# A change to a kernel

A Trainium2 kernel in Tile for eight cores. Each change is traced through the code before it is run; then its result is given, and at the end why.

## The inputs

From the reference program:

~~~python
D_MODEL = 2048
BATCH = 1
SEQ = 1024
DEPTH = 1
MIX_WIDTH = D_MODEL
DA_HEADS = 8
DA_HEAD_DIM = 64
DA_WIDTH = DA_HEADS * 2 * DA_HEAD_DIM
GDN_HEADS = 8
GDN_HEAD_DIM = 128
GDN_WIDTH = GDN_HEADS * GDN_HEAD_DIM
CONV_K = 4
GDN_CHUNK = 64
Q_BLOCK = 128
REL_BUCKETS = 32
REL_MAX_DIST = 128
RMS_EPS = 1e-6
NEG_INF = -1e30
IN_COLS = 4 * DA_WIDTH + 4 * GDN_WIDTH + 2 * GDN_HEADS
kernel_name = "hymba_diffattn_gdn_hybrid"
_drawn_inputs = setup_float32
def setup_float32(seed: int = 0) -> dict:
    key = jax.random.key(0)
    ks = jax.random.split(key, 16)
    f32 = jnp.float32
    x = jax.random.normal(ks[0], (BATCH, SEQ, D_MODEL), f32)
    norm_w = 1.0 + 0.02 * jax.random.normal(ks[1], (DEPTH, D_MODEL), f32)
    w_in = jax.random.normal(ks[2], (DEPTH, D_MODEL, IN_COLS), f32) * (D_MODEL ** -0.5)
    w_out = jax.random.normal(ks[3], (DEPTH, MIX_WIDTH, D_MODEL), f32) * (MIX_WIDTH ** -0.5)
    lambda_q1 = 0.1 * jax.random.normal(ks[4], (DEPTH, DA_HEAD_DIM), f32)
    lambda_k1 = 0.1 * jax.random.normal(ks[5], (DEPTH, DA_HEAD_DIM), f32)
    lambda_q2 = 0.1 * jax.random.normal(ks[6], (DEPTH, DA_HEAD_DIM), f32)
    lambda_k2 = 0.1 * jax.random.normal(ks[7], (DEPTH, DA_HEAD_DIM), f32)
    da_subln_w = 1.0 + 0.02 * jax.random.normal(ks[8], (DEPTH, 2 * DA_HEAD_DIM), f32)
    rel_bias = 0.5 * jax.random.normal(ks[9], (REL_BUCKETS, DA_HEADS), f32)
    conv_w = jax.random.normal(ks[10], (DEPTH, CONV_K, 3 * GDN_WIDTH), f32) * (CONV_K ** -0.5)
    a_log = jnp.log(jax.random.uniform(ks[11], (DEPTH, GDN_HEADS), f32, 1.0, 16.0))
    dt_bias = 0.1 * jax.random.normal(ks[12], (DEPTH, GDN_HEADS), f32)
    gdn_norm_w = 1.0 + 0.02 * jax.random.normal(ks[13], (DEPTH, GDN_HEAD_DIM), f32)
    final_norm_w = 1.0 + 0.02 * jax.random.normal(ks[14], (D_MODEL,), f32)
    return {"x": x, "norm_w": norm_w, "w_in": w_in, "w_out": w_out,
            "lambda_q1": lambda_q1, "lambda_k1": lambda_k1, "lambda_q2": lambda_q2, "lambda_k2": lambda_k2,
            "da_subln_w": da_subln_w, "rel_bias": rel_bias, "conv_w": conv_w, "a_log": a_log,
            "dt_bias": dt_bias, "gdn_norm_w": gdn_norm_w, "final_norm_w": final_norm_w}
def setup_float32(seed=0):
    import zlib
    import numpy as np
    out = dict(_drawn_inputs(seed))
    spreads = {}
    factors = {'norm_w': 3.085,
     'lambda_k1': 5.876,
     'lambda_q2': 6.25,
     'da_subln_w': 8.0,
     'dt_bias': 8.0,
     'gdn_norm_w': 8.0,
     'final_norm_w': 2.785}
    for name, (base, spread) in spreads.items():
        noise = np.random.default_rng([zlib.crc32(name.encode()), seed]).standard_normal(out[name].shape)
        drawn = base * np.exp(spread * noise) if base else spread * noise
        out[name] = __import__('jax').numpy.asarray(drawn.astype(out[name].dtype))
    for name, factor in factors.items():
        out[name] = (out[name] * factor).astype(out[name].dtype)
    return out
def setup_inputs():
    return {k: jnp.asarray(v).astype(jnp.bfloat16) for k, v in setup_float32(0).items()}
~~~

## The kernel

This version passes the check below.

~~~python
import math
import numpy as np
import ml_dtypes
import concourse.bass as bass
import concourse.tile as tile
from concourse import mybir
BF = mybir.dt.bfloat16
F32 = mybir.dt.float32
ALU = mybir.AluOpType
ACT = mybir.ActivationFunctionType
AX = mybir.AxisListType
T = 1024
D = 2048
KT = 16
NB = 8
EPS = 1e-6
LAMBDA_INIT = 0.8 - 0.6 * math.exp(-0.3 * 0)
CORES = ("core_a", "core_b", "hbm")
GROUPS = [list(range(8))]
NXP = 4
PIECES = [(0, 1), (2, 3), (4, 5), (6,), (7,)]
MASKED = -1e30
def input_shard_spec():
    return {
        "w_out": (None, None, CORES),
        "rel_bias": (None, CORES),
        "a_log": (None, CORES),
        "dt_bias": (None, CORES),
        "final_norm_w": (CORES,),
    }
def _bucket(n):
    n = np.maximum(n, 0)
    large = 16 + (np.log(np.maximum(n, 16).astype(np.float32) / np.float32(16)) / np.float32(math.log(128 / 16)) * np.float32(16)).astype(np.int32)
    large = np.minimum(large, 31)
    return np.where(n < 16, n, large)
def _consts():
    p = np.arange(128)
    ident = np.eye(128, dtype=np.float32)
    upper = (p[:, None] <= p[None, :]).astype(np.float32)
    masks = [((p[:, None] // 16 == p[None, :] // 16) & (p[:, None] > p[None, :]))]
    for b in (16, 32, 64):
        masks.append((p[:, None] // (2 * b) == p[None, :] // (2 * b)) & (p[:, None] // b > p[None, :] // b))
    causal = np.where(p[:, None] >= p[None, :], 0.0, MASKED)
    place = np.zeros((128, 2, 192), np.float32)
    place[p, p // 64, 64 + p % 64] = 1.0
    place = place.reshape(128, 384)
    f = np.concatenate([ident, np.ones((128, 128)), upper, causal], axis=1).astype(np.float32)
    b = np.concatenate([ident, np.ones((128, 128)), place, ident[::-1]] + [m for m in masks] + [m.T for m in masks], axis=1).astype(ml_dtypes.bfloat16)
    m = np.arange(1152)
    dist = 1023 - m
    oh = np.zeros((33, 1152), np.float32)
    bk = _bucket(dist)
    ok = dist >= 0
    oh[bk[ok], m[ok]] = 1.0
    oh[32, m[~ok]] = 1.0
    return f, b, oh.astype(ml_dtypes.bfloat16)
def kernel(tc, ins, outs):
    nc = tc.nc
    x = ins["x"][0, :, :]
    w_in = ins["w_in"][0, :, :]
    w_out = ins["w_out"][0, :, :]
    out = outs[0][0, :, :]
    cf_np, cb_np, oh_np = _consts()
    cf_d = nc.inline_tensor(cf_np, name="cf_const")
    cb_d = nc.inline_tensor(cb_np, name="cb_const")
    oh_d = nc.inline_tensor(oh_np, name="oh_const")
    rb_d = nc.dram_tensor("rb_scratch", [1, 1152], BF)
    pid = nc.partition_id()
    import contextlib
    es = contextlib.ExitStack()
    with es:
        const = es.enter_context(tc.sbuf_pool(name="const", bufs=1))
        big = es.enter_context(tc.sbuf_pool(name="big", bufs=1))
        wk = es.enter_context(tc.sbuf_pool(name="wk", bufs=2))
        psum = es.enter_context(tc.psum_pool(name="psum", bufs=2))
        ees = contextlib.ExitStack()
        early = ees.enter_context(tc.sbuf_pool(name="early", bufs=1))
        wv = w_in[:, 0:8192].rearrange("(k p) (s c) -> p k s c", p=128, s=8)
        wg = early.tile([128, KT, 3, 128], BF, name="wg")
        wqk = big.tile([128, KT, 2, 128], BF, name="wqk", tag="wqk")
        wx = big.tile([128, KT, 3, 128], BF, name="wx")
        wab = early.tile([128, KT, 16], BF, name="wab")
        xg0 = [big.tile([128, 8, 4, 64], BF, name=f"xg0{j}", tag=f"xg0{j}") for j in range(NXP)]
        xg1 = [big.tile([128, 8, 8, 64], BF, name=f"xg1{j}") for j in range(2)]
        xo = early.tile([128, D], BF, name="xo")
        xTo = early.tile([128, 2, KT, 64], BF, name="xTo")
        def xsl(kt, h, r0, r1):
            if h:
                return xg1[kt // 8][:, r0:r1, kt % 8, :]
            return xg0[kt // 4][:, r0:r1, kt % 4, :]
        def xrhs(kt, h):
            return xsl(kt, h, 0, 8)
        def wsec(dst, s0, s1, d0, k0, k1):
            for s in range(s0, s1):
                nc.sync.dma_start(out=dst[:, k0:k1, d0 + s - s0, :], in_=wv[:, k0:k1, s, bass.ds(pid * 128, 128)])
        cb = const.tile([128, 11 * 128 + 384], BF, name="cb")
        ident = cb[:, 0:128]
        onesb = cb[:, 128:256]
        place = cb[:, 256:640].rearrange("p (h c) -> p h c", h=2)
        flip = cb[:, 640:768]
        masks = [cb[:, 768 + i * 128:896 + i * 128] for i in range(4)]
        masksT = [cb[:, 1280 + i * 128:1408 + i * 128] for i in range(4)]
        cf = const.tile([128, 512], F32, name="cf")
        identf, onesf, upperf, causal = (cf[:, i * 128:(i + 1) * 128] for i in range(4))
        vrow = const.tile([32, 128], BF, name="vrow")
        nc.vector.memset(vrow[:], 0.0)
        for h in range(2):
            nc.sync.dma_start(out=xo[h * 64:(h + 1) * 64, :], in_=x[bass.ds(pid * 64 + h * 512, 64), :])
        nc.scalar.dma_start(out=cb[:, 0:128], in_=cb_d[:, 0:128])
        nc.scalar.dma_start(out=vrow[0:16, :], in_=ins["norm_w"][0, :].rearrange("(k p) -> k p", p=128))
        wsec(wg, 4, 7, 0, 0, 4)
        nc.scalar.dma_start(out=wab[:], in_=w_in[:, 8192:8208].rearrange("(k p) c -> p k c", p=128))
        nc.scalar.dma_start(out=vrow[16:28, :], in_=ins["conv_w"][0, :, :].rearrange("j (s c) -> (j s) c", c=1024)[:, bass.ds(pid * 128, 128)])
        nc.scalar.dma_start(out=vrow[28:29, :], in_=ins["da_subln_w"][:, :])
        nc.scalar.dma_start(out=vrow[29:30, :], in_=ins["gdn_norm_w"][:, :])
        ad = const.tile([128, 2], BF, name="ad")
        nc.scalar.dma_start(out=ad[:, 0:1], in_=ins["a_log"][:, :].to_broadcast([128, 1]))
        nc.scalar.dma_start(out=ad[:, 1:2], in_=ins["dt_bias"][:, :].to_broadcast([128, 1]))
        neghalf = const.tile([128, 16], F32, name="neghalf")
        nc.gpsimd.memset(neghalf[:], -0.5)
        sqo = big.tile([128, KT, 2, 128], BF, name="sqo", tag="wqk")
        rown = const.tile([128, 4], F32, name="rown")
        nc.scalar.activation(sqo[:, 0:8, :, :].rearrange("p a b c -> p (a b c)"), xo[:], ACT.Square, accum_out=rown[:, 0:1])
        nc.gpsimd.tensor_scalar(rown[:, 1:2], rown[:, 0:1], 1.0 / D, EPS, ALU.mult, ALU.add)
        nc.gpsimd.tensor_tensor(rown[:, 2:3], rown[:, 1:2], neghalf[:, 0:1], ALU.pow)
        wsec(wg, 4, 7, 0, 4, 8)
        nc.sync.dma_start(out=cb[:, 128:640], in_=cb_d[:, 128:640])
        nc.sync.dma_start(out=cf[:, 0:256], in_=cf_d[:, 0:256])
        wsec(wg, 4, 7, 0, 8, 12)
        wsec(wg, 4, 7, 0, 12, 16)
        nc.sync.dma_start(out=cf[:, 256:], in_=cf_d[:, 256:])
        nc.sync.dma_start(out=cb[:, 640:], in_=cb_d[:, 640:])
        lamv = const.tile([128, 4, 64], BF, name="lamv")
        for i, n in enumerate(("lambda_q1", "lambda_k1", "lambda_q2", "lambda_k2")):
            nc.sync.dma_start(out=lamv[:, i, :], in_=ins[n][0:1, :].to_broadcast([128, 64]))
        fw = const.tile([128, 256], BF, name="fw")
        nc.sync.dma_start(out=fw[:], in_=ins["final_norm_w"][:].unsqueeze(0).to_broadcast([128, 256]))
        rbt = const.tile([33, 1], BF, name="rbt")
        nc.vector.memset(rbt[:], MASKED)
        nc.sync.dma_start(out=rbt[0:32, :], in_=ins["rel_bias"][:, :])
        oht = early.tile([33, 1152], BF, name="oht")
        nc.sync.dma_start(out=oht[:], in_=oh_d[:, :])
        pe_order = tc.manual_schedule(engines={mybir.EngineType.PE})
        pe_order.__enter__()
        vt = const.tile([128, 32], F32, name="vt")
        vt_ps = psum.tile([128, 16], BF, name="vt_ps", tag="sc")
        nc.tensor.transpose(vt_ps[:], vrow[0:16, :], ident[0:16, 0:16])
        nc.vector.tensor_copy(vt[:, 0:16], vt_ps[:])
        arecv = const.tile([128, 8, 6], BF, name="arecv")
        asend = const.tile([128, 8, 6], BF, name="asend")
        def own(k0):
            tp = psum.tile([128, 4, 128], BF, name="tpo", tag="sc")
            for k in range(4):
                nc.tensor.transpose(tp[:, k, :], xo[:, (k0 + k) * 128:(k0 + k + 1) * 128], ident)
            nc.vector.tensor_tensor(xTo[:, :, k0:k0 + 4, :], tp[:].rearrange("p k (h t) -> p h k t", h=2), vt[:, k0:k0 + 4].unsqueeze(1).unsqueeze(3).to_broadcast([128, 2, 4, 64]), ALU.mult)
        acc = [[None] * 3, [None] * 3]
        def p1(h, s, kt):
            if kt == 0:
                acc[h][s] = psum.tile([128, 512], F32, name="acc", tag="gd1" if (h, s) in ((0, 2), (1, 1)) else "pj")
            nc.tensor.matmul(acc[h][s][:].rearrange("p (a b) -> p a b", b=64), lhsT=wg[:, kt, s, :], rhs=xrhs(kt, h), start=kt == 0, stop=kt == KT - 1)
        with tc.collective(replica_groups=GROUPS, shared_outs=[t[:] for t in xg0 + xg1] + [arecv[:]], sems=NXP + 3) as cc:
            for j in range(NXP):
                own(4 * j)
                inc = cc.remote_dma_broadcast_einops(xg0[j][:], xTo[:, 0, 4 * j:4 * j + 4, :], remote_sem=cc.sems[j], repeat="R p k t -> S p R k t")
                cc.wait_inc(cc.sems[j], inc, acquire=[xg0[j][:]])
            vt_ps2 = psum.tile([128, 32], BF, name="vt_ps2", tag="sc")
            nc.tensor.transpose(vt_ps2[:], vrow[:], ident[0:32, 0:32])
            nc.vector.tensor_copy(vt[:, 16:32], vt_ps2[:, 16:32])
            nc.vector.tensor_scalar(vt[:, 28:29], vt[:, 28:29], 1.0 - LAMBDA_INIT, None, ALU.mult)
            abo_ps = psum.tile([128, 16], F32, name="abo_ps", tag="gd0")
            for kt in range(KT):
                for h in range(2):
                    nc.tensor.matmul(abo_ps[h * 64:h * 64 + 64, :], lhsT=xTo[:, h, kt, :], rhs=wab[:, kt, :], start=kt == 0, stop=kt == KT - 1)
            abo = const.tile([128, 8, 3], F32, name="abo")
            nc.vector.tensor_scalar(abo[:, :, 0:2], abo_ps[:].rearrange("p (j h) -> p h j", j=2), rown[:, 2:3], None, ALU.mult)
            nc.vector.tensor_copy(abo[:, :, 2:3], rown[:, 2:3].unsqueeze(1).to_broadcast([128, 8, 1]))
            nc.vector.tensor_copy(asend[:, :, 0:3], abo[:])
            nc.vector.tensor_tensor(asend[:, :, 3:6], abo[:], asend[:, :, 0:3], ALU.subtract)
            dgw = [[None] * 4 for _ in range(3)]
            for s in (1, 0, 2):
                for j in range(4):
                    d = early.tile([128, 128], BF, name=f"dgw{s}{j}")
                    nc.vector.tensor_scalar(d[:], ident, vt[:, 16 + 3 * j + s:17 + 3 * j + s], None, ALU.mult)
                    dgw[s][j] = d
            inc = cc.remote_dma_broadcast_einops(arecv[:], asend[:], remote_sem=cc.sems[NXP], rearrange="R p S f -> S p R f")
            cc.wait_inc(cc.sems[NXP], inc, acquire=[arecv[:]])
            for j in range(2):
                inc = cc.remote_dma_broadcast_einops(xg1[j][:], xTo[:, 1, 8 * j:8 * j + 8, :], remote_sem=cc.sems[NXP + 1 + j], repeat="R p k t -> S p R k t")
                cc.wait_inc(cc.sems[NXP + 1 + j], inc, acquire=[xg1[j][:]])
        for w, n in ((wqk, 2), (wx, 3)):
            for i in range(n):
                nc.vector.tensor_copy(w[:, 0, i, 0:1], arecv[:, 0, 0:1])
        wsec(wqk, 0, 2, 0, 0, KT)
        wsec(wx, 2, 4, 0, 0, KT)
        wsec(wx, 7, 8, 2, 0, KT)
        for kt in range(KT - 2):
            for s in range(3):
                p1(0, s, kt)
        rstd_bc = big.tile([128, T], F32, name="rstd_bc")
        def rstd_row(h):
            rb_ps = psum.tile([128, 512], F32, name="rb_ps", tag="gd0")
            for l in range(2):
                dg = early.tile([128, 8, 64], BF, name="dg", bufs=2)
                nc.vector.tensor_tensor(dg[:], place[:, h, 64:128].unsqueeze(1).to_broadcast([128, 8, 64]), arecv[:, :, 2 + 3 * l:3 + 3 * l].to_broadcast([128, 8, 64]), ALU.mult)
                nc.tensor.matmul(rb_ps[:].rearrange("p (r i) -> p r i", r=8), lhsT=onesb, rhs=dg[:], start=l == 0, stop=l == 1)
            nc.scalar.copy(rstd_bc[:, h * 512:(h + 1) * 512], rb_ps[:])
        rstd_row(0)
        sel = psum.tile([128, 2, 4, 6], F32, name="sel", tag="sc")
        for h in range(2):
            nc.tensor.matmul(sel[:, h, :, :], lhsT=place[:, h, 64:192], rhs=arecv[:, 0::2, :], start=True, stop=False)
            nc.tensor.matmul(sel[:, h, :, :], lhsT=place[:, h, 0:128], rhs=arecv[:, 1::2, :], start=False, stop=True)
        abr = const.tile([128, NB, 6], F32, name="abr")
        nc.vector.tensor_copy(abr[:], sel[:].rearrange("p h b f -> p (h b) f"))
        nc.vector.tensor_tensor(abr[:, :, 0:3], abr[:, :, 0:3], abr[:, :, 3:6], ALU.add)
        ab = abr[:, :, 0:2]
        rstd = const.tile([128, NB], F32, name="rstd")
        nc.vector.tensor_copy(rstd[:], abr[:, :, 2])
        ea = const.tile([128, 1], F32, name="ea")
        dtb = const.tile([128, 1], F32, name="dtb")
        nc.vector.tensor_copy(dtb[:], ad[:, 1:2])
        beta = const.tile([128, NB], F32, name="beta")
        sp = const.tile([128, 4, NB], F32, name="sp")
        gdec = const.tile([128, NB], F32, name="gdec")
        nc.scalar.activation(ea[:], ad[:, 0:1], ACT.Exp)
        nc.scalar.activation(beta[:], ab[:, :, 0], ACT.Exp, scale=-1.0)
        nc.vector.tensor_scalar(beta[:], beta[:], 1.0, None, ALU.add)
        nc.vector.reciprocal(beta[:], beta[:])
        nc.vector.tensor_scalar(sp[:, 0, :], ab[:, :, 1], dtb[:], None, ALU.add)
        nc.vector.tensor_scalar(sp[:, 1, :], sp[:, 0, :], 0.0, None, ALU.max)
        nc.scalar.activation(sp[:, 2, :], sp[:, 0, :], ACT.Abs)
        nc.scalar.activation(sp[:, 2, :], sp[:, 2, :], ACT.Exp, scale=-1.0)
        nc.scalar.activation(sp[:, 3, :], sp[:, 2, :], ACT.Ln, bias=1.0)
        nc.vector.tensor_tensor(gdec[:], sp[:, 1, :], sp[:, 3, :], ALU.add)
        nc.vector.tensor_scalar(gdec[:], gdec[:], ea[:], -1.0, ALU.mult, ALU.mult)
        nbeta = const.tile([128, NB], F32, name="nbeta")
        nc.vector.tensor_scalar(nbeta[:], beta[:], -1.0, None, ALU.mult)
        hbeta = const.tile([128, NB], F32, name="hbeta")
        nc.vector.tensor_scalar(hbeta[:], beta[:], 0.5, None, ALU.mult)
        gcol = const.tile([128, NB], F32, name="gcol")
        def bc4(col, n=4):
            return col.unsqueeze(2).to_broadcast([128, n, 128])
        glast = const.tile([128, NB], F32, name="glast")
        Dm, Dn, eG = [], [], []
        def decay_sums():
            gc_ps = psum.tile([128, NB], F32, name="gc_ps", tag="sc")
            nc.tensor.matmul(gc_ps[:], lhsT=upperf, rhs=gdec[:], start=True, stop=True)
            nc.vector.tensor_copy(gcol[:], gc_ps[:])
        def decay(h):
            hs = slice(h * 4, h * 4 + 4)
            gr_ps = psum.tile([128, 4, 128], F32, name="gr_ps", tag="sc")
            gu = early.tile([128, 4, 128], F32, name="gu", bufs=1)
            nc.vector.tensor_tensor(gu[:], upperf.unsqueeze(1).to_broadcast([128, 4, 128]), bc4(gdec[:, hs]), ALU.mult)
            nc.tensor.matmul(gr_ps[:], lhsT=onesf, rhs=gu[:], start=True, stop=True)
            nc.vector.tensor_copy(glast[:, hs], gr_ps[:, :, 127])
            md = early.tile([128, 4, 128], F32, name="md", bufs=2)
            nc.vector.tensor_tensor(md[:], causal.unsqueeze(1).to_broadcast([128, 4, 128]), gr_ps[:], ALU.subtract)
            Dh = big.tile([128, 4, 128], BF, name=f"Dm{h}")
            Nh = big.tile([128, 4, 128], BF, name=f"Dn{h}")
            eh = big.tile([128, 4, 128], BF, name=f"eG{h}")
            nc.scalar.activation(eh[:], gr_ps[:], ACT.Exp)
            for c in range(4):
                nc.scalar.activation(Dh[:, c, :], md[:, c, :], ACT.Exp, bias=gcol[:, h * 4 + c:h * 4 + c + 1])
            nc.vector.tensor_tensor(Nh[:], Dh[:], bc4(nbeta[:, hs]), ALU.mult)
            Dm.append(Dh)
            Dn.append(Nh)
            eG.append(eh)
        pre = [early.tile([128, T + 3], BF, name=f"pre{s}") for s in range(3)]
        for s in range(3):
            nc.gpsimd.memset(pre[s][:, 0:3], 0.0)
        G = [{}, {}]
        def conv(g, fill):
            d = G[g]
            tag = f"gd{g}"
            for s in (1, 0, 2):
                nc.vector.tensor_tensor(pre[s][:, 3 + g * 512:3 + (g + 1) * 512], acc[g][s][:], rstd_bc[:, g * 512:(g + 1) * 512], ALU.mult)
            us = d["us"] = {}
            for s in (1, 0, 2):
                ps = psum.tile([128, 512], F32, name="cv", tag=tag)
                for j in range(4):
                    nc.tensor.matmul(ps[:], lhsT=dgw[s][j][:], rhs=pre[s][:, j + g * 512:j + (g + 1) * 512], start=j == 0, stop=j == 3)
                th = early.tile([128, 512], F32, name="cth", bufs=2)
                nc.scalar.activation(th[:], ps[:], ACT.Tanh, scale=0.5)
                u = early.tile([128, 4, 128], BF, name=f"u{s}", bufs=1 if s == 2 else 2)
                nc.vector.scalar_tensor_tensor(u[:].rearrange("p a b -> p (a b)"), th[:], 1.0, ps[:], ALU.add, ALU.mult)
                fill(s)
                us[s] = u
        for kt in range(KT - 2, KT):
            for s in range(3):
                p1(0, s, kt)
        for kt in range(8):
            p1(1, 1, kt)
        rest = list(range(8, KT))
        def fill(s):
            if s == 0:
                decay_sums()
                decay(0)
            if s == 2:
                p1(1, 1, rest.pop(0))
                p1(1, 1, rest.pop(0))
                decay(1)
        conv(0, fill)
        for kt in rest:
            p1(1, 1, kt)
        rstd_row(1)
        pe_order.__exit__(None, None, None)
        expg = const.tile([128, NB], F32, name="expg")
        egl = const.tile([128, NB], F32, name="egl")
        kdf = const.tile([128, NB], F32, name="kdf")
        bge = const.tile([128, NB], F32, name="bge")
        nc.scalar.activation(expg[:], gcol[:], ACT.Exp)
        nc.scalar.activation(egl[:], glast[:], ACT.Exp)
        nc.vector.tensor_tensor(kdf[:], glast[:], gcol[:], ALU.subtract)
        nc.scalar.activation(kdf[:], kdf[:], ACT.Exp)
        nc.vector.tensor_tensor(bge[:], beta[:], expg[:], ALU.mult)
        def prep(g):
            d = G[g]
            tag = f"gd{g}"
            gs = slice(g * 4, g * 4 + 4)
            us = d["us"]
            st_ps = psum.tile([128, 2, 4], F32, name="st_ps", tag=tag)
            for i, s in enumerate((1, 0)):
                sq = early.tile([128, 4, 128], BF, name="sq")
                nc.scalar.activation(sq[:], us[s][:], ACT.Square)
                for c in range(4):
                    nc.tensor.matmul(st_ps[:, i, c:c + 1], lhsT=sq[:, c, :], rhs=onesb[:, 0:1], start=True, stop=True)
            rqk = const.tile([128, 2, 4], F32, name=f"rqk{g}")
            nc.vector.tensor_scalar(rqk[:, 0, :], st_ps[:, 0, :], 4.0 * EPS, None, ALU.add)
            nc.vector.tensor_scalar(rqk[:, 1, :], st_ps[:, 1, :], 128.0, 512.0 * EPS, ALU.mult, ALU.add)
            for i in range(2):
                nc.gpsimd.tensor_tensor(rqk[:, i, :], rqk[:, i, :], neghalf[:, 0:4], ALU.pow)
            tok = {}
            for nm, s, sc in (("k", 1, rqk[:, 0, :]), ("q", 0, rqk[:, 1, :]), ("v", 2, hbeta[:, gs])):
                tp = psum.tile([128, 4, 128], BF, name="tpk", tag=tag)
                for c in range(4):
                    nc.tensor.transpose(tp[:, c, :], us[s][:, c, :], ident)
                o = big.tile([128, 4, 128], BF, name=f"tok_{nm}{g}")
                nc.vector.tensor_tensor(o[:], tp[:], bc4(sc), ALU.mult)
                tok[nm] = o
                if nm != "v":
                    tp = psum.tile([128, 4, 128], BF, name="tph", tag=tag)
                    for c in range(4):
                        nc.tensor.transpose(tp[:, c, :], o[:, c, :], ident)
                    o2 = big.tile([128, 4, 128], BF, name=f"hT_{nm}{g}")
                    nc.scalar.copy(o2[:], tp[:])
                    tok[nm + "T"] = o2
            d["khT"], d["qhT"], d["vb"] = tok["kT"], tok["qT"], tok["v"]
            d["kbg"] = big.tile([128, 4, 128], BF, name=f"kbg{g}")
            nc.gpsimd.tensor_tensor(d["kbg"][:], tok["k"][:], bc4(bge[:, gs]), ALU.mult)
            d["kdec"] = tok["k"]
            nc.gpsimd.tensor_tensor(tok["k"][:], tok["k"][:], bc4(kdf[:, gs]), ALU.mult)
            d["qgT"] = eG[g]
            nc.gpsimd.tensor_tensor(eG[g][:], tok["qT"][:], eG[g][:], ALU.mult)
        def invert(g):
            d = G[g]
            tag = f"gd{g}"
            khT, qhT, kbg = d["khT"], d["qhT"], d["kbg"]
            YT = d["YT"] = big.tile([128, 4, 128], BF, name=f"YT{g}", tag=f"tok_q{g}")
            nwT = d["nwT"] = big.tile([128, 4, 128], BF, name=f"nwT{g}", tag=f"hT_k{g}")
            qkT = d["qkT"] = big.tile([128, 4, 128], BF, name=f"qkT{g}")
            pool = early if g == 0 else wk
            def gp(dt=F32):
                return psum.tile([128, 4, 128], dt, name="gp", tag=tag)
            def st(nm):
                if nm in ("N1T", "N2T", "N3T"):
                    return pool.tile([128, 4, 128], BF, name=nm, bufs=1)
                return pool.tile([128, 4, 128], BF, name="st", bufs=8)
            def mm4(lhs, rhs, dt=F32):
                ps = gp(dt)
                for c in range(4):
                    nc.tensor.matmul(ps[:, c, :], lhsT=lhs[:, c, :], rhs=rhs[:, c, :], start=True, stop=True)
                return ps
            def tr4(a):
                ps = gp(BF)
                for c in range(4):
                    nc.tensor.transpose(ps[:, c, :], a[:, c, :], ident)
                return ps
            def ev(nm, ps, eng):
                o = st(nm)
                if eng == "a":
                    nc.scalar.copy(o[:], ps[:])
                else:
                    nc.vector.tensor_copy(o[:], ps[:])
                return o
            def evadd(nm, ps, a):
                o = st(nm)
                nc.vector.tensor_tensor(o[:], ps[:], a[:], ALU.add)
                return o
            def mask(nm, a, m, eng):
                o = st(nm)
                eng.tensor_tensor(o[:], a[:], m.unsqueeze(1).to_broadcast([128, 4, 128]), ALU.mult)
                return o
            kk = mm4(khT, khT)
            N = st("N")
            nc.vector.tensor_tensor(N[:], kk[:], Dn[g][:], ALU.mult)
            nt_ps = tr4(N)
            NT = ev("NT", nt_ps, "a")
            N0T = mask("N0T", NT, masksT[0], nc.vector)
            N0 = mask("N0", N, masks[0], nc.vector)
            NlT = [None] + [mask(f"N{l}T", NT, masksT[l], nc.gpsimd if l == 3 else nc.vector) for l in (1, 2, 3)]
            idb = ident.unsqueeze(1).to_broadcast([128, 4, 128])
            Y = st("Y0")
            nc.vector.tensor_tensor(Y[:], N0T[:], idb, ALU.add)
            P, PT = N0, N0T
            for lv in range(3):
                P2 = ev("P", mm4(PT, P), "a")
                if lv < 2:
                    P2T = ev("PT", mm4(P, PT), "v")
                    PT = P2T
                P = P2
                Y = evadd("Y", mm4(P, Y), Y)
            X = ev("X", tr4(Y), "a")
            for l in (1, 2, 3):
                C = ev("C", mm4(NlT[l], X), "a")
                if l < 3:
                    Xn = evadd("Xn", mm4(Y, C), X)
                    Y = evadd("Y", mm4(C, Y), Y)
                    X = Xn
                else:
                    ps = mm4(C, Y)
                    nc.vector.tensor_tensor(YT[:], ps[:], Y[:], ALU.add)
            nc.scalar.mul(nwT[:], mm4(kbg, YT)[:], -1.0)
            qk = mm4(qhT, khT)
            qkm = st("qkm")
            nc.vector.tensor_tensor(qkm[:], qk[:], Dm[g][:], ALU.mult)
            nc.scalar.copy(qkT[:], tr4(qkm)[:])
        state = {}
        oraw = [wk.tile([128, 4, 128], F32, name=f"oraw{h}", bufs=1) for h in range(2)]
        def chain(b):
            d, c = G[b // 4], b % 4
            tag = "gd0"
            S, Sb = state.get("S"), state.get("Sb")
            vn_ps = psum.tile([128, 128], F32, name="vn_ps", tag=tag)
            nc.tensor.matmul(vn_ps[:], lhsT=d["YT"][:, c, :], rhs=d["vb"][:, c, :], start=True, stop=b == 0)
            if b:
                nc.tensor.matmul(vn_ps[:], lhsT=d["nwT"][:, c, :], rhs=Sb[:], start=False, stop=True)
            vn = wk.tile([128, 128], BF, name="vn")
            nc.vector.tensor_copy(vn[:], vn_ps[:])
            if b < NB - 1:
                kv = psum.tile([128, 128], F32, name="kv", tag=tag)
                nc.tensor.matmul(kv[:], lhsT=d["kdec"][:, c, :], rhs=vn[:], start=True, stop=True)
                Sbn = wk.tile([128, 128], BF, name="Sb")
                Sn = wk.tile([128, 128], F32, name="S")
                if b:
                    nc.vector.scalar_tensor_tensor(Sbn[:], S[:], egl[:, b:b + 1], kv[:], ALU.mult, ALU.add)
                    nc.vector.scalar_tensor_tensor(Sn[:], S[:], egl[:, b:b + 1], kv[:], ALU.mult, ALU.add)
                else:
                    nc.vector.tensor_copy(Sbn[:], kv[:])
                    nc.vector.tensor_copy(Sn[:], kv[:])
                state["S"], state["Sb"] = Sn, Sbn
            og_ps = psum.tile([128, 128], F32, name="og_ps", tag=tag)
            if b:
                nc.tensor.matmul(og_ps[:], lhsT=d["qgT"][:, c, :], rhs=Sb[:], start=True, stop=False)
            nc.tensor.matmul(og_ps[:], lhsT=d["qkT"][:, c, :], rhs=vn[:], start=b == 0, stop=True)
            nc.scalar.copy(oraw[b // 4][:, c, :], og_ps[:])
        prep(0)
        invert(0)
        for s in (0, 2):
            for kt in range(KT):
                p1(1, s, kt)
        conv(1, lambda s: None)
        prep(1)
        for b in range(4):
            chain(b)
        invert(1)
        lam = const.tile([128, 4], F32, name="lam")
        nc.vector.tensor_copy(lam[:, 0:2], gcol[:, 0:2])
        lj = early.tile([128, 64], F32, name="lj")
        for i in range(2):
            nc.vector.tensor_tensor_reduce(lj[:], lamv[:, 2 * i, :], lamv[:, 2 * i + 1, :], 1.0, 0.0, ALU.mult, ALU.add, lam[:, i:i + 1])
        nc.scalar.activation(lam[:, 0:2], lam[:, 0:2], ACT.Exp)
        nc.vector.tensor_tensor(lam[:, 2:3], lam[:, 1:2], lam[:, 0:1], ALU.subtract)
        nc.vector.tensor_scalar(lam[:, 2:3], lam[:, 2:3], -LAMBDA_INIT, None, ALU.add)
        rbrow = early.tile([1, 1152], BF, name="rbrow")
        for c in range(3):
            rps = psum.tile([1, 384], F32, name="rps", tag="sc")
            nc.tensor.matmul(rps[:], lhsT=rbt[:], rhs=oht[:, c * 384:(c + 1) * 384], start=True, stop=True)
            nc.scalar.copy(rbrow[:, c * 384:(c + 1) * 384], rps[:])
        nc.sync.dma_start(out=rb_d[:, :], in_=rbrow[:])
        biast = big.tile([128, T], BF, name="biast")
        src = rb_d[:, :]
        biasr = early.tile([128, T], BF, name="biasr")
        nc.sync.dma_start(out=biasr[:], in_=bass.AP(src.tensor, 0, [[1, 128], [1, T]]))
        for h in range(2):
            fps = psum.tile([128, 512], F32, name="fps", tag="sc")
            nc.tensor.matmul(fps[:], lhsT=flip, rhs=biasr[:, h * 512:(h + 1) * 512], start=True, stop=True)
            nc.scalar.copy(biast[:, h * 512:(h + 1) * 512], fps[:])
        qT = big.tile([128, T], BF, name="qT")
        kTt = big.tile([128, T], BF, name="kTt")
        def run(gen):
            for _ in gen:
                pass
        def project_qk(h):
            for s, dst in ((0, qT), (1, kTt)):
                ps = psum.tile([128, 512], F32, name="pqk", tag="pj")
                for kt in range(KT):
                    nc.tensor.matmul(ps[:].rearrange("p (a b) -> p a b", b=64), lhsT=wqk[:, kt, s, :], rhs=xrhs(kt, h), start=kt == 0, stop=kt == KT - 1)
                    if kt < KT - 1:
                        yield 0.26
                if s == 0:
                    nc.vector.scalar_tensor_tensor(dst[:, h * 512:(h + 1) * 512], ps[:], 0.125, rstd_bc[:, h * 512:(h + 1) * 512], ALU.mult, ALU.mult)
                else:
                    nc.vector.tensor_tensor(dst[:, h * 512:(h + 1) * 512], ps[:], rstd_bc[:, h * 512:(h + 1) * 512], ALU.mult)
                yield 0.26
        for b in range(4, NB):
            chain(b)
        vda, gz = [None] * 2, [[None] * 2, [None] * 2]
        pending, deferred = [], []
        def v_tokens(h, vT):
            tp = psum.tile([128, 4, 128], BF, name="vtp", tag="gd1" if h else "pj")
            for c in range(4):
                nc.tensor.transpose(tp[:, c, :], vT[:, c * 128:(c + 1) * 128], ident)
            vda[h] = big.tile([128, 4, 128], BF, name=f"vda{h}")
            nc.vector.tensor_tensor(vda[h][:], tp[:], bc4(rstd[:, h * 4:h * 4 + 4]), ALU.mult)
        def project(h, sections=(0, 1, 2)):
            hs = slice(h * 512, h * 512 + 512)
            vT = None
            for s in sections:
                ps = psum.tile([128, 512], F32, name="pvz", tag="pj")
                for kt in range(KT):
                    nc.tensor.matmul(ps[:].rearrange("p (a b) -> p a b", b=64), lhsT=wx[:, kt, s, :], rhs=xrhs(kt, h), start=kt == 0, stop=kt == KT - 1)
                    if kt < KT - 1:
                        yield 0.26
                    if vT is not None and kt == 3:
                        v_tokens(h, vT)
                        vT = None
                        yield 0.27
                if s == 0:
                    vT = wk.tile([128, 512], BF, name="vT", bufs=1)
                    nc.scalar.copy(vT[:], ps[:])
                    if s == sections[-1]:
                        pending.append((h, vT))
                else:
                    xh = wk.tile([128, 512], F32, name="xh", bufs=1)
                    nc.vector.scalar_tensor_tensor(xh[:], ps[:], 0.5, rstd_bc[:, hs], ALU.mult, ALU.mult)
                    th = wk.tile([128, 512], F32, name="th", bufs=1)
                    nc.scalar.activation(th[:], xh[:], ACT.Tanh)
                    gz[s - 1][h] = big.tile([128, 512], BF, name=f"gz{s}{h}")
                    g = gz[s - 1][h]
                    if h == 0:
                        nc.vector.scalar_tensor_tensor(g[:], th[:], 1.0, xh[:], ALU.add, ALU.mult)
                    else:
                        deferred.append(lambda g=g, th=th, xh=xh: nc.vector.scalar_tensor_tensor(g[:], th[:], 1.0, xh[:], ALU.add, ALU.mult))
                yield 0.26
        gdn_ogs = [None] * 2
        def gdn_norm(h):
            s1 = wk.tile([128, 8], F32, name="gdn_s")
            jk = wk.tile([128, 128], BF, name="jk")
            for c in range(4):
                nc.scalar.activation(jk[:], oraw[h][:, c, :], ACT.Square, accum_out=s1[:, c:c + 1])
            nc.gpsimd.tensor_scalar(s1[:, 0:4], s1[:, 0:4], 1.0 / 128, EPS, ALU.mult, ALU.add)
            nc.gpsimd.tensor_tensor(s1[:, 4:8], s1[:, 0:4], neghalf[:, 0:4], ALU.pow)
            gdn_ogs[h] = s1
        def gdn_scale(h):
            s1 = gdn_ogs[h]
            ogs = wk.tile([128, 4, 128], BF, name=f"gdn_ogs{h}", bufs=1)
            for c in range(4):
                nc.scalar.activation(ogs[:, c, :], oraw[h][:, c, :], ACT.Copy, scale=s1[:, 4 + c:5 + c])
            gdn_ogs[h] = ogs
        def gdn_out(h):
            ogs = gdn_ogs[h]
            tp = psum.tile([128, 4, 128], BF, name="gtp", tag="gd0" if h else "gd1")
            for c in range(4):
                nc.tensor.transpose(tp[:, c, :], ogs[:, c, :], ident)
            mine = late.tile([128, 512], BF, name="mineg", bufs=1)
            nc.vector.scalar_tensor_tensor(mine[:], tp[:].rearrange("p c t -> p (c t)"), vt[:, 29:30], gz[1][h][:], ALU.mult, ALU.mult)
            return mine
        st = [{} for _ in range(NB)]
        def a_scores(b, m):
            n = (b + 1) * 128
            d = st[b].setdefault(m, {})
            sb = d["sb"] = wk.tile([128, T], F32, name="sb")
            mx = d["mx"] = wk.tile([128, 4], F32, name="mx", bufs=4)
            pieces = [(c0, min(c0 + 512, n)) for c0 in range(0, n, 512)]
            d["last"] = len(pieces) - 1
            for pi, (c0, c1) in enumerate(pieces):
                sps = psum.tile([128, 512], F32, name="sps", tag="gd0" if m and b > 2 else "sc")
                nc.tensor.matmul(sps[:, 0:c1 - c0], lhsT=qT[m * 64:(m + 1) * 64, b * 128:(b + 1) * 128], rhs=kTt[m * 64:(m + 1) * 64, c0:c1], start=True, stop=True)
                off = T - n
                nc.vector.tensor_tensor_reduce(sb[:, c0:c1], sps[:, 0:c1 - c0], biast[:, off + c0:off + c1], -1.0, 3e38 if pi == 0 else mx[:, 0:1], ALU.add, ALU.min, mx[:, pi:pi + 1])
        def a_exp(b, m):
            n = (b + 1) * 128
            d = st[b][m]
            mx, last = d["mx"], d["last"]
            pt = d["pt"] = late.tile([128, T], BF, name=f"pt{m}")
            nc.scalar.activation(pt[:, 0:n], d["sb"][:, 0:n], ACT.Exp, scale=-1.0, bias=mx[:, last:last + 1], accum_out=mx[:, 2:3])
        def a_dg(b, m):
            d = st[b][m]
            mx = d["mx"]
            nc.vector.reciprocal(mx[:, 3:4], mx[:, 2:3])
            dgb = d["dg"] = wk.tile([128, 128], BF, name=f"dgb{m}")
            if m == 0:
                nc.vector.tensor_scalar(dgb[:], ident, mx[:, 3:4], None, ALU.mult)
            else:
                nc.vector.tensor_scalar(dgb[:], ident, mx[:, 3:4], lam[:, 2:3], ALU.mult, ALU.mult)
        def a_ap(b):
            at = st[b]["at"] = late.tile([128, T], BF, name="at", bufs=1)
            for c0 in range(0, b + 1, 4):
                c1 = min(c0 + 4, b + 1)
                aps = psum.tile([128, 512], F32, name="aps", tag="gd1")
                for c in range(c0, c1):
                    for m in range(2):
                        nc.tensor.matmul(aps[:, (c - c0) * 128:(c - c0 + 1) * 128], lhsT=st[b][m]["pt"][:, c * 128:(c + 1) * 128], rhs=st[b][m]["dg"][:], start=m == 0, stop=m == 1)
                nc.scalar.copy(at[:, c0 * 128:c1 * 128], aps[:, 0:(c1 - c0) * 128])
        def a_av(b):
            at = st[b]["at"]
            o_ps = psum.tile([128, 128], F32, name="o_ps", tag="gd1")
            for c in range(b + 1):
                nc.tensor.matmul(o_ps[:], lhsT=at[:, c * 128:(c + 1) * 128], rhs=vda[c // 4][:, c % 4, :], start=c == 0, stop=c == b)
            oda = st[b]["oda"] = wk.tile([128, 128], F32, name="oda")
            s1 = st[b]["s1"] = wk.tile([128, 4], F32, name="eps_s")
            jk = wk.tile([128, 128], BF, name="jk")
            nc.scalar.copy(oda[:], o_ps[:])
            nc.scalar.activation(jk[:], oda[:], ACT.Square, accum_out=s1[:, 0:1])
            nc.gpsimd.tensor_scalar(s1[:, 0:1], s1[:, 0:1], 1.0 / 128, EPS, ALU.mult, ALU.add)
            nc.gpsimd.tensor_tensor(s1[:, 1:2], s1[:, 0:1], neghalf[:, 0:1], ALU.pow)
        def a_ogs(b):
            ogs = st[b]["ogs"] = wk.tile([128, 128], BF, name="ogs")
            nc.scalar.activation(ogs[:], st[b]["oda"][:], ACT.Copy, scale=st[b]["s1"][:, 1:2])
        run(project_qk(0))
        run(project(0))
        gdn_norm(0)
        gdn_scale(0)
        ees.close()
        late = es.enter_context(tc.sbuf_pool(name="late", bufs=2, reuse_waits="tile"))
        gathg = [late.tile([128, 8, 512], BF, name=f"gathg{i}", bufs=1) for i in range(2)]
        gathd = [big.tile([128, 8, 256], BF, name=f"gathd{i}", tag=f"xg0{i + 2}") if i < 2 else late.tile([128, 8, len(p) * 128], BF, name=f"gathd{i}", bufs=1) for i, p in enumerate(PIECES)]
        yall = [late.tile([128, 8, len(p) * 258], BF, name=f"yall{i}", bufs=1) for i, p in enumerate(PIECES)]
        xv = x.rearrange("(b p) d -> p b d", p=128)
        ET = mybir.EngineType
        order = tc.manual_schedule(engines={ET.PE, ET.DVE, ET.Activation, ET.Pool})
        with tc.collective(replica_groups=GROUPS, shared_outs=[t[:] for t in gathg + gathd + yall], sems=2 + 2 * len(PIECES)) as cc:
            order.__enter__()
            nsem = [0]
            wo = []
            xres = late.tile([128, NB, 256], BF, name="xres", bufs=1)
            nc.sync.dma_start(out=xres[:], in_=xv[:, :, bass.ds(pid * 256, 256)])
            for j in range(2):
                wo.append(big.tile([128, 8, 2, 128], BF, name=f"wo{j}", tag=f"xg0{j}"))
                nc.sync.dma_start(out=wo[j][:].rearrange("p k a c -> p k (a c)"), in_=w_out[j * 1024:(j + 1) * 1024, :].rearrange("(k p) c -> p k c", p=128))
            def send(dst, src, pat):
                sem = cc.sems[nsem[0]]
                nsem[0] += 1
                inc = cc.remote_dma_broadcast_einops(dst, src, remote_sem=sem, repeat=pat)
                cc.wait_inc(sem, inc, acquire=[dst])
            ops = {}
            def part(i, which, tag, start):
                for bb, blk in enumerate(PIECES[i]):
                    if start:
                        ops[blk] = psum.tile([128, 256], F32, name="ops", tag=tag)
                        nc.tensor.matmul(ops[blk][:], lhsT=ident, rhs=xres[:, blk, :], start=True, stop=False)
                        yield 0.13
                    src, c0 = (gathg[blk // 4], (blk % 4) * 128) if which else (gathd[i], bb * 128)
                    for r_ in range(8):
                        nc.tensor.matmul(ops[blk][:], lhsT=src[:, r_, c0:c0 + 128], rhs=wo[which][:, r_, :, :].rearrange("p a c -> p (a c)"), start=False, stop=not start and r_ == 7)
                        yield 0.13
            def outproj(i, tag="pj"):
                first = 1 if i < 2 else 0
                yield from part(i, first, tag, True)
                yield from project_out(i, 1 - first)
            def project_out(i, which):
                blocks = PIECES[i]
                yield from part(i, which, None, False)
                ysend = late.tile([128, 2 * 258], BF, name="ysend")
                n = len(blocks)
                yf = late.tile([128, 2], F32, name="yf")
                for bb, blk in enumerate(blocks):
                    yj = wk.tile([128, 256], BF, name="yj")
                    nc.scalar.activation(yj[:], ops[blk][:], ACT.Square, accum_out=yf[:, bb:bb + 1])
                    nc.vector.tensor_tensor(ysend[:, bb * 256:(bb + 1) * 256], ops[blk][:], fw[:], ALU.mult)
                yl = ysend[:, n * 256:]
                nc.vector.tensor_copy(yl[:, 0:n], yf[:, 0:n])
                nc.vector.tensor_tensor(yl[:, n:2 * n], yf[:, 0:n], yl[:, 0:n], ALU.subtract)
                send(yall[i][:], ysend[:, 0:n * 258], "R p f -> S p R f")
                yield 0.0
            def finish(i):
                blocks = PIECES[i]
                n = len(blocks)
                fs = wk.tile([128, 2, 2], F32, name="fs")
                for bb in range(n):
                    nc.vector.tensor_reduce(fs[:, 0, bb:bb + 1], yall[i][:, :, n * 256 + bb::n], axis=AX.XY, op=ALU.add)
                nc.vector.tensor_scalar(fs[:, 0, 0:n], fs[:, 0, 0:n], 1.0 / D, EPS, ALU.mult, ALU.add)
                nc.gpsimd.tensor_tensor(fs[:, 1, 0:n], fs[:, 0, 0:n], neghalf[:, 0:n], ALU.pow)
                for bb, blk in enumerate(blocks):
                    ot = yall[i][:, :, bb * 256:(bb + 1) * 256]
                    nc.vector.tensor_scalar(ot, ot, fs[:, 1, bb:bb + 1], None, ALU.mult)
                    nc.sync.dma_start(out=out[blk * 128:(blk + 1) * 128, :].rearrange("p (r c) -> p r c", r=8), in_=ot)
            where = {b: (i, p.index(b)) for i, p in enumerate(PIECES) for b in p}
            mines = {}
            def a_tp(b):
                i, off = where[b]
                if off == 0:
                    mines[i] = late.tile([128, 256], BF, name="mine")
                tp = psum.tile([128, 128], BF, name="otp", tag="gd1")
                nc.tensor.transpose(tp[:], st[b]["ogs"][:], ident)
                nc.vector.scalar_tensor_tensor(mines[i][:, off * 128:off * 128 + 128], tp[:], vt[:, 28:29], gz[0][b // 4][:, (b % 4) * 128:(b % 4 + 1) * 128], ALU.mult, ALU.mult)
                if b == PIECES[i][-1]:
                    send(gathd[i][:], mines[i][:, 0:len(PIECES[i]) * 128], "R p f -> S p R f")
            queue = []
            def fill(us):
                while queue and us > 0.05:
                    c = next(queue[0], None)
                    if c is None:
                        queue.pop(0)
                    else:
                        us -= c
            def drain():
                fill(1e9)
            def defer():
                while deferred:
                    deferred.pop(0)()
            def gdn_send():
                defer()
                send(gathg[1][:], gdn_out(1)[:], "R p f -> S p R f")
                yield 0.26
            def slot(b, fa, fb, fc, fd, tps=None, mid=()):
                more = b + 1 < NB
                if b > 0:
                    a_ogs(b - 1)
                if more:
                    a_scores(b + 1, 0)
                    a_exp(b + 1, 0)
                fill(fa)
                if pending:
                    v_tokens(*pending.pop())
                defer()
                for t in ([b - 1] if b > 0 else []) if tps is None else tps:
                    a_tp(t)
                if more:
                    a_scores(b + 1, 1)
                fill(fb)
                a_ap(b)
                for p in mid:
                    p()
                if more:
                    a_exp(b + 1, 1)
                    a_dg(b + 1, 0)
                fill(fc)
                a_av(b)
                if more:
                    a_dg(b + 1, 1)
                fill(fd)
            queue += [project_qk(1), project(1, (0,)), outproj(0)]
            for m in range(2):
                a_scores(0, m)
            for m in range(2):
                a_exp(0, m)
            fill(0.6)
            for m in range(2):
                a_dg(0, m)
            slot(0, 0.5, 0.8, 1.0, 0.8)
            send(gathg[0][:], gdn_out(0)[:], "R p f -> S p R f")
            slot(1, 0.5, 1.0, 1.0, 0.8)
            slot(2, 0.5, 1.2, 1.0, 0.8)
            slot(3, 1.2, 1.0, 1.2, 0.8)
            slot(4, 1.2, 0.8, 1.2, 0.8)
            drain()
            queue += [project(1, (1,)), project(1, (2,)), gdn_send(), outproj(1)]
            slot(5, 1.2, 0.8, 1.2, 1.0, tps=[], mid=[lambda: gdn_norm(1)])
            slot(6, 1.2, 0.8, 1.2, 0.8, tps=[4, 5], mid=[lambda: finish(0), lambda: gdn_scale(1)])
            slot(7, 1.2, 0.8, 1.5, 1.5)
            a_ogs(7)
            drain()
            a_tp(7)
            run(outproj(2))
            finish(1)
            run(outproj(3))
            run(outproj(4))
            for i in range(2, 5):
                finish(i)
            order.__exit__(None, None, None)
~~~

## The check

Each version is built for the chip and then run in the instruction-level simulator with its race detector on. The run must end, and the outputs must be finite and agree with the reference within bounds. A version can fail by a data race, a semaphore race, a deadlock, NaN or inf, wrong values, a read of memory that it has not written, or a refusal by the build. The simulator fills memory that was never written with NaN and refuses most reads of bytes that still belong to an earlier tile. Tile gives a tile its slot at its first write; tiles of one tag take their slots in the order in which the code first writes them, while other ready work may be reordered; a deadlock over slots is found when the kernel is built.

## Change 1, to the kernel above

~~~diff
--- before.py
+++ after.py
@@ -708,10 +708,12 @@
             def defer():
                 while deferred:
                     deferred.pop(0)()
-            def gdn_send():
-                defer()
-                send(gathg[1][:], gdn_out(1)[:], "R p f -> S p R f")
-                yield 0.26
+            def gate_and_send():
+                for i, c in enumerate(project(1, (1,))):
+                    yield c
+                    if i == 4:
+                        defer()
+                        send(gathg[1][:], gdn_out(1)[:], "R p f -> S p R f")
             def slot(b, fa, fb, fc, fd, tps=None, mid=()):
                 more = b + 1 < NB
                 if b > 0:
@@ -752,16 +754,18 @@
             slot(1, 0.5, 1.0, 1.0, 0.8)
             slot(2, 0.5, 1.2, 1.0, 0.8)
             slot(3, 1.2, 1.0, 1.2, 0.8)
-            slot(4, 1.2, 0.8, 1.2, 0.8)
+            slot(4, 1.2, 0.8, 1.2, 0.8, mid=[lambda: gdn_norm(1)])
             drain()
-            queue += [project(1, (1,)), project(1, (2,)), gdn_send(), outproj(1)]
-            slot(5, 1.2, 0.8, 1.2, 1.0, tps=[], mid=[lambda: gdn_norm(1)])
-            slot(6, 1.2, 0.8, 1.2, 0.8, tps=[4, 5], mid=[lambda: finish(0), lambda: gdn_scale(1)])
-            slot(7, 1.2, 0.8, 1.5, 1.5)
+            queue += [project(1, (2,)), gate_and_send(), outproj(1), outproj(2)]
+            slot(5, 1.5, 1.2, 1.5, 1.5, tps=[], mid=[lambda: gdn_scale(1)])
+            slot(6, 1.5, 1.2, 1.5, 1.5, tps=[])
+            defer()
+            for b in (4, 5):
+                a_tp(b)
+            slot(7, 1.5, 1.2, 1.5, 1.5, mid=[lambda: finish(0)])
             a_ogs(7)
             drain()
             a_tp(7)
-            run(outproj(2))
             finish(1)
             run(outproj(3))
             run(outproj(4))
~~~

### Trace

1. Hunks.
 - `gdn_send` is replaced by `gate_and_send`. It drives `project(1, (1,))` (PSUM `pj`, tags `xh`, `th`) and, when resumed after yield 4, runs `defer()` and the `gathg[1]` send (PSUM `gd0`, `mineg`, one semaphore).
 - `slot(4)` gains `gdn_norm(1)` as mid (`gdn_s`, `jk`, Pool and Activation).
 - The queue becomes `project(1, (2,))`, `gate_and_send()`, `outproj(1)`, `outproj(2)`.
 - Slot 5 has `gdn_scale(1)` as mid; slot 6 has no mid and `tps=[]`; then `defer()` and `a_tp(4)`, `a_tp(5)`; slot 7 has `finish(0)` as mid.
 - `run(outproj(2))` is removed, because that generator is now queued. Fill budgets grow.

2. `gdn_norm(1)` in slot 4. It reads `oraw[h][:, c, :]` for h=1, written by `nc.scalar.copy(oraw[b // 4][:, c, :], og_ps[:])` in `chain(4)` to `chain(7)`, all traced before `order`. It writes `gdn_s`, bufs=2: the first slot went to h=0 and the second goes here. `gdn_scale(1)` takes `s1 = gdn_ogs[h]`, which is the statistics tile until it is replaced. The norm is in slot 4 and the scale in slot 5, so the object has the right kind. This closes at the call order.

3. When does the send fire, and has `gdn_scale(1)` run by then? A `project` section yields 0.26 sixteen times. The queue is empty after `drain()`.
 - Slot 5 `fill(1.5)`: five yields leave 0.2, above 0.05, so a sixth runs. Total 6.
 - `fill(1.2)`: four leave 0.16, so a fifth runs. Total 11.
 - `a_ap(5)`, then mid `gdn_scale(1)`.
 - `fill(1.5)`: five more complete the sixteen of section 2; 0.2 remains; the exhausted generator is popped at no cost; the gate yields i=0.
 - `fill(1.5)` after `a_av(5)`: six yields, i=1 to 6. The resume after i=4 runs the send.
 `gdn_out(1)` therefore finds `gdn_ogs[1]` holding the scaled bf16 tile. Closed by `gdn_ogs[h] = ogs` in the mid.

4. Is `gz[1][1]` written before `gdn_out(1)` reads `gz[1][h][:]`? Section 2 sets `gz[s - 1][h]`, so s=2 gives `gz[1][1]`, and appends the lambda at its sixteenth yield. The gate's `defer()` executes that lambda on the line before the send. Writer and reader are both VectorE instructions, and the dependence is tracked by tile. The lambda binds `g=g, th=th, xh=xh`, so the later section's names do not replace them. Closed.

5. `xh` and `th` have bufs=1. Could the second section write them before the deferred reader of the first is issued, giving a slot cycle under the manual order? The second section's `xh` write follows `kt == 15`, after i=14, and the first lambda was run after i=4. On DVE the order is lambda, `mineg`, then the new `xh`; Activation's new `th` waits on the earlier lambda. All edges point backwards. Section order 2 then 1 changes no tile size. The question closes on i=4 preceding i=15.

6. PSUM at the send. `gtp` takes `gd0`, while the gate's accumulation is open in a `pj` tile; bufs=2 tiles pad to a bank each, so the transposes' bit clearing stays in another bank. The Trainium skill's PSUM page says a starting matmul clears bits over its own bank and quadrants only. Earlier `gd0` users are `sps` of `a_scores(6, 1)`: n=896, two pieces, both read by `tensor_tensor_reduce` issued earlier in slot 5. `gtp` waits for the older slot's reader, already queued on DVE. `mineg` bufs=1 waits for the `gathg[0]` send, issued after slot 0. No cycle.

7. Slot 6 walk.
 - `fill(1.5)`: i=7 to 12. The slot's own `defer()` finds nothing.
 - `fill(1.2)`: i=13, 14, 15, leaving 0.42; at i=15 `gz[0][1]` is created and its lambda deferred. The gate is popped and `outproj(1)` gives three yields of 0.13.
 - Two `fill(1.5)`: twelve yields each, so `outproj(1)` stands at 27.
 Does `a_tp(4)` read `gz[0][b // 4]` = `gz[0][1]` as None or unwritten? It exists since i=15, and the new line `defer()` before the loop writes it. Closed by that line.

8. Tile `ogs`, bufs=2. `a_ogs(4)` is in slot 5 and `a_ogs(5)` in slot 6; both stay live until the new loop. The third writer, `a_ogs(6)`, opens slot 7, after `a_tp(4)` and `a_tp(5)` have been issued on PE. Two slots suffice. `mine` bufs=2: `mines[2]` is allocated at `a_tp(4)` and reuses the slot of `mines[0]`, long sent. `otp` uses `gd1` after `a_av(6)`; its earlier readers are already issued. Clean.

9. `outproj(1)` and `pj`. Its part yields 18 over `gathg[0]`, then 16 over `gathd[1]`, 34 in all. `gathg[0]` was sent after slot 0 and `gathd[1]` by `a_tp(3)` in slot 4. `ops[2]` and `ops[3]` hold both `pj` slots after the last `pvz` is read by DVE. Nothing else requests `pj` until `outproj(2)`, which follows in the same queue.

10. Slot 7 walk. `fill(1.5)`: seven yields (0.91) end the matmuls of `outproj(1)`; the next resume evacuates, sends `yall[1]` and yields 0.0; the pop leaves 0.59, and five yields of `outproj(2)` follow. Its first operands are `xres` and `gathd[2]`. Is `gathd[2]` sent before PE is made to wait? `a_tp(5)` meets `b == PIECES[i][-1]` for i=2 and sends it before slot 7 starts, on all cores. `ops[4]` waits on the readers of `ops[2]`, issued in `project_out`. No forward edge.

11. The rest of `outproj(2)`. It needs 34 yields; five are gone. `fill(1.2)` gives ten, `fill(1.5)` twelve, and the remaining seven, with the send, complete within the last `fill(1.5)`. The second part reads `gathg[1]`, sent in slot 5. `a_tp(6)` falls among these matmuls and uses `gd1`. `a_av(7)` and `a_ap(7)` also use `gd1`, so open `ops` banks are untouched. `ysend` bufs=2: the third takes the slot of the first, whose send precedes. Then `drain()` leaves nothing, and `ops[6]` in `run(outproj(3))` finds a freed slot.

12. Semaphores. Sends in new order: `gathg[0]`, `gathd[0]`, `gathd[1]` and `yall[0]` by the drain, then `gathg[1]`, `gathd[2]`, `yall[1]`, `gathd[3]`, `yall[2]`, `gathd[4]`, `yall[3]`, `yall[4]`: twelve against `sems=2 + 2 * len(PIECES)` = 12. Each index is used once, and the same program assigns the same index on every core. Each wait concerns a send already issued by every core at that program point, so no ring of cores forms. Closed.

13. `finish(0)` in slot 7 and `finish(1)` after `a_tp(7)`. `yall[0]` was sent no later than the drain after slot 4; `yall[1]` in slot 7's first fill. Both precede the readers. `finish(2)` to `finish(4)` still run last, and `yall[2]` is sent before that. Each output block is still stored once. SBUF does not grow: no new tag or larger tile appears.

14. Weighing. No step left a fault. The riskiest access is the read of `gz[1][1]` and the scaled tile by `gdn_out(1)` inside the gate; the `defer()` line there and `gdn_scale(1)` eleven yields into the section before close it. The single-buffer `xh`/`th` reuse is held by the same `defer()`. The forecast is a pass, with remaining doubt over Pool ordering inside the remote sends.

Verdict before the run: it passes the check (chance of passing: 88 in 100).

### Result

The version passed the check.

## Why change 1 passed

A near version read memory that it had not written, or went out of bounds:

~~~text
concourse.bass_interp.WorkerFailure: Worker process crashed during simulation: 5 (exit code 1)
Worker 5 raised RuntimeError: Attempt to read data for sbuf tensor gz11_1827 (id: 330) accessed memory that's uninitialized
~~~

From that version to this one:

~~~diff
--- before.py
+++ after.py
@@ -760,4 +760,5 @@
             slot(5, 1.5, 1.2, 1.5, 1.5, tps=[], mid=[lambda: gdn_scale(1)])
             slot(6, 1.5, 1.2, 1.5, 1.5, tps=[])
+            defer()
             for b in (4, 5):
                 a_tp(b)
~~~

The place most easily broken is `a_tp(4)`, which reads `gz[0][b // 4]`, that is `gz[0][1]`, a tile named `gz11`. For h = 1 `project` allocates it but only appends the gate product to `deferred`; whoever calls `defer()` first writes the bytes.

With section (1,) now queued second, it reaches its sixteenth yield in slot 6's `fill(1.2)`. Slot 6's own `defer()` has already run, after `fill(1.5)`, and found nothing. The next call inside a slot is slot 7's, after the new loop over `(4, 5)`. The added `defer()` before that loop issues the write on VectorE ahead of the read in `a_tp(4)`.

The near version differs only by that line. Its message, "Attempt to read data for sbuf tensor gz11_1827 ... uninitialized", names the same tile; the reading instruction is not printed, likely the `scalar_tensor_tensor` of `a_tp(4)`.

In the earlier passing kernel `project(1, (1,))` was queued first and ended in slot 5, so slot 6's own `defer()` preceded `tps=[4, 5]`.

The other deferred tile, `gz[1][1]`, is written by the `defer()` in `gate_and_send` just before `gdn_out(1)`. The deciding rule, that a deferred write must be traced before its reader, comes from the code; the message shows the violation.

On a chip. No chip run of this version is shown, and a pass in the simulator leaves that open.

The trace in hindsight. The forecast was right. Step 7 decided it: it placed the append at i=15 in slot 6, asked about `gz[0][1]` and closed on the added `defer()`, the line the near version lacks.

Step 11 is false in "`fill(1.2)` gives ten" and "the remaining seven": nine yields of 0.13 leave 0.03, below 0.05, so nine run; 5 + 9 + 12 = 26 and eight remain, 1.04 of the last 1.5, so the send still completes there. Step 9 is false in "18 over `gathg[0]`": sixteen read it and two read `xres`.

Step 14's doubt about Pool ordering inside the remote sends is settled for the simulator only.

To carry over. When queued generators that append deferred writes are reordered, recount at which fill each append happens and confirm that a `defer()` is traced between it and the first reader of that tile.
